# A change to a kernel

A Trainium2 kernel in Tile. Each change is traced through the code before it is run; then its result is given, and at the end why.

## The inputs

From the reference program:

~~~python
D_MODEL = 1024
BATCH = 1
SEQ = 256
DEPTH = 2
HEAD_DIM = 64
A_HEADS = 4
IDX_HEADS = 8
IDX_DIM = 64
DSA_TOPK_MAX = 256
DSA_IDX_SCALE = (IDX_HEADS ** -0.5) * (IDX_DIM ** -0.5)
B_HEADS = 4
MOBA_BLOCK = 256
MOBA_TOPK = 3
MOBA_Q_CHUNK = 64
C_HEADS = 8
Q_BLOCK = 128
D_FF = 2816
ROPE_THETA = 10000.0
RMS_EPS = 1e-6
A_WIDTH = A_HEADS * HEAD_DIM
B_WIDTH = B_HEADS * HEAD_DIM
C_WIDTH = C_HEADS * HEAD_DIM
MIX_WIDTH = A_WIDTH + B_WIDTH + C_WIDTH
IN_SIZES = (A_WIDTH, HEAD_DIM, HEAD_DIM, IDX_HEADS * IDX_DIM, IDX_DIM, IDX_HEADS,
            B_WIDTH, B_WIDTH, B_WIDTH,
            C_WIDTH, C_WIDTH, C_WIDTH, C_HEADS, C_WIDTH)
IN_WIDTH = sum(IN_SIZES)
kernel_name = "hybrid_dsa_moba_fox_macaron"
_drawn_inputs = setup_inputs
def setup_inputs(seed: int = 0) -> dict:
    key = jax.random.key(seed)
    ks = jax.random.split(key, 24)
    def w(k, shape, fan_in):
        return jax.random.normal(k, shape, jnp.float32) * (fan_in ** -0.5)
    def gain(k, shape):
        return 1.0 + 0.05 * jax.random.normal(k, shape, jnp.float32)
    return {
        "x": jax.random.normal(ks[0], (BATCH, SEQ, D_MODEL), jnp.float32),
        "ffn1_norm": gain(ks[1], (DEPTH, D_MODEL)),
        "ffn1_w_gate": w(ks[2], (DEPTH, D_MODEL, D_FF), D_MODEL),
        "ffn1_w_up": w(ks[3], (DEPTH, D_MODEL, D_FF), D_MODEL),
        "ffn1_w_down": w(ks[4], (DEPTH, D_FF, D_MODEL), D_FF),
        "mix_norm": gain(ks[5], (DEPTH, D_MODEL)),
        "w_in": w(ks[6], (DEPTH, D_MODEL, IN_WIDTH), D_MODEL),
        "forget_bias": jax.random.uniform(ks[7], (DEPTH, C_HEADS), jnp.float32, 1.0, 4.0),
        "a_q_norm": gain(ks[8], (DEPTH, HEAD_DIM)),
        "a_k_norm": gain(ks[9], (DEPTH, HEAD_DIM)),
        "b_q_norm": gain(ks[10], (DEPTH, HEAD_DIM)),
        "b_k_norm": gain(ks[11], (DEPTH, HEAD_DIM)),
        "c_q_norm": gain(ks[12], (DEPTH, HEAD_DIM)),
        "c_k_norm": gain(ks[13], (DEPTH, HEAD_DIM)),
        "w_out": w(ks[14], (DEPTH, MIX_WIDTH, D_MODEL), MIX_WIDTH),
        "ffn2_norm": gain(ks[15], (DEPTH, D_MODEL)),
        "ffn2_w_gate": w(ks[16], (DEPTH, D_MODEL, D_FF), D_MODEL),
        "ffn2_w_up": w(ks[17], (DEPTH, D_MODEL, D_FF), D_MODEL),
        "ffn2_w_down": w(ks[18], (DEPTH, D_FF, D_MODEL), D_FF),
    }
def setup_inputs(seed=0):
    import zlib
    import numpy as np
    out = dict(_drawn_inputs(seed))
    spreads = {}
    factors = {'a_q_norm': 6.051,
     'a_k_norm': 5.381,
     'b_q_norm': 6.539,
     'b_k_norm': 7.018,
     'c_q_norm': 6.051,
     'c_k_norm': 5.632}
    for name, (base, spread) in spreads.items():
        noise = np.random.default_rng([zlib.crc32(name.encode()), seed]).standard_normal(out[name].shape)
        drawn = base * np.exp(spread * noise) if base else spread * noise
        out[name] = __import__('jax').numpy.asarray(drawn.astype(out[name].dtype))
    for name, factor in factors.items():
        out[name] = (out[name] * factor).astype(out[name].dtype)
    return out
~~~

## The kernel

This version passes the check below. Parts that the changes do not touch are left out, as marked.

~~~python
import itertools
from contextlib import ExitStack
import numpy as np
import concourse.bass as bass
import concourse.tile as tile
from concourse import mybir
from concourse._compat import with_exitstack
F32 = mybir.dt.float32
F32R = mybir.dt.float32r
I32 = mybir.dt.int32
AF = mybir.ActivationFunctionType
ALU = mybir.AluOpType
AX = mybir.AxisListType
PSUM = bass.MemoryType.PSUM
P = 128
S = 256
D = 1024
KT = D // P
DFF = 2816
NF = DFF // P
DEPTH = 2
HD = 64
TOPK = 64
EPS = 1e-6
NEG = -1e30
IDX_SCALE = (8 ** -0.5) * (64 ** -0.5)
RSQRT_MAGIC = 1597463007.0 - (1 << 22) - (1 << 30)
RAW_BUFS = 5
SPLIT_BUFS = 8
HID_BUFS = 6
DOWN_LAG = 4
WARM = 6
BRIDGE = 3
P_BUFS = 4
EARLY = "Q S q m0 e0 m1 e1 m2 e2 b0 b1 m3 B0 B1 e3 j"
AC_ORDER = """
# ... lines 37 to 42 left out
B_TURN, A_ROPE, B_STEP, A_ROOT, A_TURN, SUMS_STEP, TOP_STEP, A_STEP = 18, 18, 20, 21.3, 28.5, 21, 15, 30
CHUNKS = [
# ... lines 45 to 53 left out
OUT_ORDER = [2, 3, 0, 1, 4, 5, 6, 7]
class Weights:
    def __init__(self, tc, raw_pool, split_pool):
        self.nc = tc.nc
        self.raw_pool, self.split_pool = raw_pool, split_pool
        self.raws, self.units = [], []
        self.raw_tiles, self.split_tiles, self.srcs = {}, {}, {}
        self.left = []
        self.by_hand = 0
        self.n_dma = self.n_raw_done = self.n_split = self.n_low = self.n_used = 0
    def add_raw(self, shape, parts):
        self.raws.append((shape, parts))
        self.left.append(0)
        return len(self.raws) - 1
    def add_unit(self, raw, view, n, shape):
        self.units.append((raw, view, n, shape))
        self.left[raw] += 1
    def issue(self):
        while self.n_dma < len(self.raws) and self.n_dma < self.n_raw_done + RAW_BUFS:
            shape, parts = self.raws[self.n_dma]
            n = shape[0] * shape[1]
            t = self.raw_pool.tile([P, 2048], F32, name="raw", tag="raw")
            self.raw_tiles[self.n_dma] = t[:, :n].rearrange("p (a b) -> p a b", a=shape[0])
            if self.n_dma >= self.by_hand:
                for i in range(len(parts)):
                    self.load(self.n_dma, i)
            self.n_dma += 1
    def load(self, raw, i):
        at, src = self.raws[raw][1][i]
        self.nc.sync.dma_start(self.raw_tiles[raw][at], src)
    def pump(self, count=1, low=None):
        for _ in range(count):
            if self.n_split - self.n_used >= SPLIT_BUFS - 1:
                return
            if self.n_split < len(self.units):
                self.high()
            if self.n_low < self.n_split - (self.n_split < len(self.units)):
                self.low(low)
    def high_tiles(self):
        raw, view, n, shape = self.units[self.n_split]
        src = view(self.raw_tiles[raw])
        h = self.split_pool.tile([P, 1024], F32R, name="wh", tag="wh")
        l = self.split_pool.tile([P, 1024], F32R, name="wl", tag="wl")
        hv = h[:, :n].rearrange("p (a b) -> p a b", a=shape)
        lv = l[:, :n].rearrange("p (a b) -> p a b", a=shape)
        self.split_tiles[self.n_split] = (hv, lv)
        self.srcs[self.n_split] = src
        self.n_split += 1
        return src, hv, lv
    def high(self):
        src, hv, _ = self.high_tiles()
        self.nc.scalar.copy(hv, src)
    def low(self, engine=None):
        hv, lv = self.split_tiles[self.n_low]
        (engine or self.nc.vector).tensor_tensor(lv, self.srcs[self.n_low], hv.bitcast(F32), op=ALU.subtract)
        self.low_done()
    def low_done(self):
        del self.srcs[self.n_low]
        raw = self.units[self.n_low][0]
        self.n_low += 1
        self.left[raw] -= 1
        if self.left[raw] == 0:
            self.n_raw_done += 1
            self.issue()
    def unit(self, i):
        assert self.n_low > i
        return self.split_tiles[i]
    def take(self):
        while self.n_low <= self.n_used:
            self.low()
        r = self.split_tiles.pop(self.n_used)
        self.n_used += 1
        return r
@with_exitstack
def kernel_body(ctx: ExitStack, tc: tile.TileContext, x, ffn1_norm, ffn1_w_gate, ffn1_w_up, ffn1_w_down,
# ... lines 129 to 131 left out
    cp = ctx.enter_context(tc.tile_pool(name="cp", bufs=1))
    raw_pool = ctx.enter_context(tc.tile_pool(name="raw", bufs=RAW_BUFS))
    split_pool = ctx.enter_context(tc.tile_pool(name="split", bufs=SPLIT_BUFS))
    xp = ctx.enter_context(tc.tile_pool(name="xp", bufs=1))
    hp = ctx.enter_context(tc.tile_pool(name="hp", bufs=HID_BUFS))
    tp = ctx.enter_context(tc.tile_pool(name="tp", bufs=9))
    sm = ctx.enter_context(tc.tile_pool(name="sm", bufs=4))
    at = ctx.enter_context(tc.tile_pool(name="at", bufs=1))
    pp = ctx.enter_context(tc.tile_pool(name="pp", bufs=4))
    psum = ctx.enter_context(tc.tile_pool(name="psum", bufs=4, space=PSUM))
    dp = ctx.enter_context(tc.tile_pool(name="dp", bufs=1, space=bass.MemoryType.DRAM))
    ctx.enter_context(tc.manual_schedule())
    V, A, G, T = nc.vector, nc.scalar, nc.gpsimd, nc.tensor
    def bank(tag):
        return psum.tile([P, 512], F32, name="ps_" + tag, tag=tag)
    def turn(ps, i, src):
        for e, b in enumerate(ps):
            r = slice(64 * e, 64 * e + 64)
            T.transpose(b[:, 64 * i:64 * i + 64], src[r], ident[r, r])
    def turned(ps, dst, copies):
        for e, copy in enumerate(copies):
            d = dst[..., 64 * e:64 * e + 64]
            n = 64
            for k in d.shape[1:-1]:
                n *= k
            src = ps[e][:, :n]
            if len(d.shape) == 3:
                src = src.rearrange("p (b j) -> p b j", j=64)
            else:
                src = src.rearrange("p (a b j) -> p a b j", a=d.shape[1], j=64)
            copy(d, src)
    def by_block(ap):
        return ap.rearrange("p h (t c) -> p (h t) c", c=P)
    def tmp(n):
        return tp.tile([P, 512], F32, name="tmp", tag="tmp")[:, :n]
    trunk = xp.tile([P, 2, D], F32, name="trunk")
    cst = cp.tile([P, 384], F32, name="cst")
    ident = cp.tile([P, P], F32, name="ident")
    rows, more_rows = tmp(P)[:16], tmp(P)[:32]
    gT = cp.tile([P, 48], F32, name="gT")
    def load_gains(to, g, eng):
        eng.dma_start(to, g.rearrange("l (k p) -> (l k) p", p=P))
    def turn_gains():
        ps = bank("gu")
        T.transpose(ps[:, :16], rows, ident[:16, :16])
        V.tensor_copy(gT[:, 0:16], ps[:, :16])
    ones = cp.tile([P, P], F32, name="ones")
    G.memset(ones, 1.0)
    minus_half = cp.tile([P, 32], F32, name="minus_half")
    G.memset(minus_half, -0.5)
    G.affine_select(out=ident, in_=ones, pattern=[[-1, P]], compare_op=ALU.is_equal, fill=0.0, base=0,
                    channel_multiplier=1)
    def load_x(mp):
        cols = slice(256 * mp, 256 * mp + 256)
        nc.sync.dma_start(trunk[:, :, cols], x[0].rearrange("(t p) d -> p t d", p=P)[:, :, cols])
    load_x(0)
    load_gains(rows, ffn1_norm, nc.scalar)
    A.activation(tmp(P), ones, AF.Exp)
    def head_gains(l):
        gb = at.tile([P, 4, HD], F32, name="gb", tag="sg")
        for i, g in enumerate((a_q_norm, a_k_norm, b_q_norm, b_k_norm)):
            nc.sync.dma_start(gb[:, i], bass.AP(tensor=g.tensor, offset=g.offset + l * HD, ap=[[0, P], [1, HD]]))
        return gb
    W = Weights(tc, raw_pool, split_pool)
    def add_ffn(wg, wu, wd, first=False):
        gsrc, usrc, dsrc = (w.rearrange("(k p) c -> p k c", p=P) for w in (wg, wu, wd))
        rid = {}
        def half(kind, i):
            j = i // 2
            if (kind, j) not in rid:
                if kind == "d":
                    rid[kind, j] = W.add_raw((2, D), [(np.s_[:], dsrc[:, 2 * j:2 * j + 2, :])])
                else:
                    src = gsrc if kind == "g" else usrc
                    src = src[:, :, 256 * j:256 * j + 256]
                    cuts = [np.s_[:]]
                    if first and j < 2:
                        cuts = ([np.s_[:, 0:2], np.s_[:, 2:4], np.s_[:, 4:8]],
                                [np.s_[:, :, 0:P], np.s_[:, :, P:2 * P]])[j]
                    rid[kind, j] = W.add_raw((KT, 256), [(c, src[c]) for c in cuts])
            o = i % 2
            if kind == "d":
                W.add_unit(rid[kind, j], lambda r, o=o: r[:, o:o + 1, :], D, 1)
            elif first and j == 0:
                W.add_unit(rid[kind, j], lambda r, o=o: r[:, 4 * o:4 * o + 4], D, 4)
            else:
                W.add_unit(rid[kind, j], lambda r, o=o: r[:, :, o * P:(o + 1) * P], D, KT)
        for f in range(NF):
            half("g", f)
            half("u", f)
            if f == NF - 1:
                half("d", f - 1 - DOWN_LAG)
            if DOWN_LAG <= f != NF - 2:
                half("d", f - DOWN_LAG)
        for k in range(NF - DOWN_LAG, NF):
            half("d", k)
    def add_mixer(wi, wo):
        isrc = wi.rearrange("(k p) c -> p k c", p=P)
        osrc = wo.rearrange("(k p) c -> p k c", p=P)
        for _, cols in CHUNKS:
            n = sum(c[1] for c in cols)
            for hf in range(2):
                r = W.add_raw((4, n), [(np.s_[:, :, o:o + w], isrc[:, 4 * hf:4 * hf + 4, c:c + w])
                                       for c, w, o in cols])
                for i in range(2):
                    W.add_unit(r, lambda r, i=i: r[:, 2 * i:2 * i + 2, :], 2 * n, 2)
        for j in range(0, 8, 2):
            k0 = OUT_ORDER[j]
            r = W.add_raw((2, D), [(np.s_[:], osrc[:, k0:k0 + 2, :])])
            for i in range(2):
                W.add_unit(r, lambda r, i=i: r[:, i:i + 1, :], D, 1)
    for l in range(DEPTH):
        add_ffn(ffn1_w_gate[l], ffn1_w_up[l], ffn1_w_down[l], l == 0)
        add_mixer(w_in[l], w_out[l])
        add_ffn(ffn2_w_gate[l], ffn2_w_up[l], ffn2_w_down[l])
    W.by_hand = 4
# ... lines 248 to 264 left out
    W.issue()
    fb = cp.tile([P, DEPTH, 8], F32, name="fb")
    gc = cp.tile([P, 2, DEPTH], F32, name="gc")
    def load_small():
        nc.sync.dma_start(cst, const)
        nc.sync.dma_start(fb, bass.AP(tensor=forget_bias.tensor, offset=forget_bias.offset,
                                      ap=[[0, P], [8, DEPTH], [1, 8]]))
        for i, g in enumerate((c_q_norm, c_k_norm)):
            for e in range(2):
                nc.sync.dma_start(gc[HD * e:HD * (e + 1), i], g.rearrange("l d -> d l"))
    future = cst[:, 0:P]
    cs = cst[:, P:3 * P].rearrange("p (t c) -> p t c", t=2)
    causal = cp.tile([P, 3 * P], F32, name="causal")
    cqa = [at.tile([P, 8, HD], F32, name=f"cqa{t}", tag=f"cqa{t}") for t in range(2)]
    cka = [at.tile([P, 8, HD], F32, name=f"cka{t}", tag=f"cka{t}") for t in range(2)]
    va = [at.tile([P, 8, HD], F32, name=f"va{t}", tag=f"va{t}") for t in range(2)]
    lf = at.tile([P, 2, 8], F32, name="lf", tag="lf")
    sums_of = dp.tile([8, S], F32, name="sums_of")
    vA = [at.tile([P, HD], F32, name=f"vA{t}", tag=f"vA{t}") for t in range(2)]
    vB = [at.tile([P, 4, HD], F32, name=f"vB{t}", tag=f"vB{t}") for t in range(2)]
    def mm(o, l, r, start, stop):
        T.matmul(o, l, r, start=start, stop=stop, skip_group_check=True)
    def mm3(o, lhs, rhs, start, stop):
        mm(o, lhs[0], rhs[0], start, False)
        mm(o, lhs[0], rhs[1], False, False)
        mm(o, lhs[1], rhs[0], False, stop)
    def rsqrt(dst, src, per, n, tag):
        y = sm.tile([P, 32], F32, name="y_" + tag, tag="y_" + tag, bufs=1)[:, :n]
        V.tensor_scalar(dst, src, per, EPS, op0=ALU.mult, op1=ALU.add)
        G.tensor_tensor(y, dst, minus_half[:, :n], op=ALU.pow)
        return y
    class Norm:
        def __init__(self, which, l):
            self.col = 16 * which + 8 * l
            self.x = xp.tile([P, KT, 2, S], F32R, name="xhl", tag="xhl")
            self.h, self.l = self.x[:, :, 0], self.x[:, :, 1]
            self.ss = sm.tile([P, 4], F32, name="ss4", tag="ss4")
        def high(self, m, src):
            A.activation(self.h[:, m], src, AF.Copy, scale=gT[:, self.col + m:self.col + m + 1])
        def low(self, m, src):
            V.scalar_tensor_tensor(self.l[:, m], src, gT[:, self.col + m:self.col + m + 1],
                                   self.h[:, m].bitcast(F32), op0=ALU.mult, op1=ALU.subtract)
        def turn(self, mp):
            ps = bank("acc").rearrange("p (m s) -> p m s", m=2)
            for t in range(2):
                for i in range(2):
                    T.transpose(ps[:, i, t * P:(t + 1) * P], trunk[:, t, (2 * mp + i) * P:(2 * mp + i + 1) * P], ident)
            return ps
        def half(self, c):
            ps = [self.turn(2 * c + i) for i in range(2)]
            srcs = [(4 * c + i, ps[i // 2][:, i % 2]) for i in range(4)]
            for m, src in srcs:
                self.high(m, src)
            for m, src in srcs:
                self.low(m, src)
            for t in range(2):
                self.squares(t, c)
        def squares(self, t, c):
            A.activation(tmp(512), trunk[:, t, 512 * c:512 * c + 512], AF.Square,
                         accum_out=self.ss[:, 2 * c + t:2 * c + t + 1])
        def sums(self):
            a = sm.tile([P, 2], F32, name="msq", tag="msq")
            V.tensor_tensor(a, self.ss[:, 0:2], self.ss[:, 2:4], op=ALU.add)
            self.r = rsqrt(a, a, 1.0 / D, 2, "n")
        def broadcast(self, more=False):
            ps = bank("acc")
            for t in range(2):
                T.transpose(ps[:, t * P:(t + 1) * P], self.r[:, t:t + 1].to_broadcast([P, P]), ident)
            if more:
                T.transpose(ps[:, S:S + 32], more_rows, ident[:32, :32])
            self.rb = xp.tile([P, S], F32, name="rb", tag="rb")
            A.copy(self.rb, ps[:, :S])
            if more:
                A.copy(gT[:, 16:48], ps[:, S:S + 32])
    def tokens(o, q, hid, w, start, stop, cols=slice(0, 512)):
        t, c = q % 2, q // 2
        mm3(o, [h[:, t * P:(t + 1) * P] for h in hid], [v[:, 0, 512 * c + cols.start:512 * c + cols.stop] for v in w],
            start, stop)
    def residual(q, ps, factor, cols=slice(0, 512)):
        t, c = q % 2, q // 2
        d = trunk[:, t, 512 * c + cols.start:512 * c + cols.stop]
        V.scalar_tensor_tensor(d, ps, factor, d, op0=ALU.mult, op1=ALU.add)
        return d
    def ffn(norm, nxt, aside=None, first=False):
        hid = {}
        def down(k):
            w = W.take()
            for q in range(4):
                tokens(acc[q], q, hid[k], w, k == 0, False)
            del hid[k]
        def finish(ks):
            ws = [(k, W.take()) for k in ks]
            dst = out[0].rearrange("(t p) d -> p t d", p=P)
            for q in range(4):
                for c in ((0, 512),) if q < 3 else ((0, 256), (256, 512)):
                    c = slice(*c)
                    o = bank("gu")[:, :S] if c.start else acc[q][:, c]
                    if c.start:
                        residual(q, acc[q][:, c], 0.25, c)
                    for k, w in ws:
                        tokens(o, q, hid[k], w, c.start > 0 and k == ks[0], k == ks[-1], c)
                    d = residual(q, o, 0.25, c)
                    at = 512 * (q // 2) + c.start
                    nc.sync.dma_start(dst[:, q % 2, at:at + c.stop - c.start], d)
        class Pair:
            def __init__(self, ws=None):
                self.ws = ws or [[[v[:, k] for k in range(KT)] for v in W.take()] for _ in range(2)]
                self.ps = [bank("gu").rearrange("p (a b) -> p a b", a=2) for _ in range(2)]
            def wide(self, ks):
                for w, ps in zip(self.ws, self.ps):
                    for k in ks:
                        mm(ps, w[0][k], norm.x[:, k], k == 0, False)
            def narrow(self, ks):
                for w, ps in zip(self.ws, self.ps):
                    for k in ks:
                        mm(ps[:, 0], w[1][k], norm.h[:, k], False, k == KT - 1)
            def swapped(self, between):
                for w, ps in zip(self.ws, self.ps):
                    for k in range(KT):
                        mm(ps[:, 0], w[1][k], norm.h[:, k], k == 0, False)
                between()
                for w, ps in zip(self.ws, self.ps):
                    for k in range(KT):
                        mm(ps, w[0][k], norm.x[:, k], False, k == KT - 1)
                return self.ps
            def both(self, ks=range(KT)):
                self.wide(ks)
                self.narrow(ks)
                return self.ps
        def summed(ps):
            o = tmp(S)
            A.copy(o, ps[:, 1])
            V.tensor_tensor(o, ps[:, 0], o, op=ALU.add)
            return o
        def gated(t_):
            V.tensor_tensor(t_, t_, norm.rb, op=ALU.mult)
            th = tmp(S)
            A.activation(th, t_, AF.Tanh, scale=0.5)
            return t_, th
        def hidden(f, t_, th, u, pumps=1):
            late = f >= NF - 2
            V.tensor_tensor(t_, u, t_, op=ALU.mult)
            hh = hp.tile([P, S], F32R, name="hh", tag="hh")
            hl = hp.tile([P, S], F32R, name="hl", tag="hl")
            (V.tensor_copy if late else A.copy)(hh, t_)
            if not late:
                W.pump(pumps)
            V.tensor_tensor(hl, t_, hh.bitcast(F32), op=ALU.subtract)
            if late:
                W.pump(pumps)
            hid[f] = (hh, hl)
        def silu(t_, th):
            V.scalar_tensor_tensor(t_, th, 1.0, t_, op0=ALU.add, op1=ALU.mult)
            V.tensor_tensor(t_, t_, norm.rb, op=ALU.mult)
        def opening():
            low = [W.high_tiles() for _ in range(2)]
            p0, p1 = (Pair([[[v[:, k, f * P:(f + 1) * P] for k in range(4)] for v in (h, l)] for _, h, l in low])
                      for f in range(2))
            def split(i, m, high, E):
                src, h, l = low[i]
                ks = slice(2 * m, 2 * m + 2)
                high(h[:, ks], src[:, ks])
                E.tensor_tensor(l[:, ks], src[:, ks], h[:, ks].bitcast(F32), op=ALU.subtract)
            def wide(i, k):
                for p in (p0, p1):
                    mm(p.ps[i], p.ws[i][0][k], norm.x[:, k], k == 0, False)
            def narrow(i, k):
                for p in (p0, p1):
                    mm(p.ps[i][:, 0], p.ws[i][1][k], norm.h[:, k], False, False)
            def turn(mp):
                ps = []
                for m in (2 * mp, 2 * mp + 1):
                    ps.append(bank("acc")[:, :S])
                    for t in range(2):
                        T.transpose(ps[-1][:, t * P:(t + 1) * P], trunk[:, t, m * P:(m + 1) * P], ident)
                return ps
            def parts(mp, ps):
                for i in range(2):
                    norm.high(2 * mp + i, ps[i])
                for i in range(2):
                    norm.low(2 * mp + i, ps[i])
            def squares(c):
                for t in range(2):
                    norm.squares(t, c)
            xT = turn(0)
            warm_up(BRIDGE)
            for m in range(2):
# ... lines 452 to 457 left out
                if m:
                    xT = turn(2)
                for k in ks:
                    narrow(0, k)
                if m:
                    squares(0)
                    parts(2, xT)
                xT = turn(2 * m + 1)
                for k in ks:
                    wide(1, k)
# ... lines 468 to 470 left out
            for _ in range(2):
                W.low_done()
                W.take()
            src, h, _ = W.high_tiles()
            G.tensor_copy(h, src)
# ... lines 476 to 478 left out
            squares(1)
            high = [W.take() for _ in range(2)]
            for f, p in enumerate((p0, p1)):
                for w, u in zip(p.ws, high):
                    for part, v in zip(w, u):
                        part.extend(v[:, k, f * P:(f + 1) * P] for k in range(4))
            return p0, p1
        lo, hi = range(KT // 2), range(KT // 2, KT)
        if first:
            p0, p1 = opening()
        else:
            p0, p1 = Pair(), Pair()
            p0.wide(lo)
            norm.half(1)
            p0.narrow(lo)
            p1.both(lo)
        W.pump()
        norm.sums()
        (g0, u0), (g1, u1) = p0.both(hi), p1.ps
        W.pump()
        g0, u0 = summed(g0), summed(u0)
        W.pump()
        p1.wide(hi)
        norm.broadcast(first)
        p1.narrow(hi)
        W.pump()
        t_, th = gated(g0)
        if not first:
            W.pump()
        silu(t_, th)
        hidden(0, t_, th, u0, int(not first))
        acc = [bank("acc") for _ in range(4)]
        for f in range(1, NF):
            last = f == NF - 1
            def lagging():
                if DOWN_LAG <= f != NF - 2:
                    down(f - DOWN_LAG - last)
            if f == 1:
                g, u = g1, u1
            elif f % 2:
                g, u = Pair().swapped(lagging)
            else:
                p = Pair()
                p.wide(range(KT))
                lagging()
                p.narrow(range(KT))
                g, u = p.ps
            if last:
                W.pump()
            low_first = first and f == 1
            g = summed(g)
            if low_first:
                W.low()
            if not last:
                u = summed(u)
            t_, th = gated(g)
            if last:
                W.low()
                down(f - DOWN_LAG)
            else:
                if low_first:
                    W.high()
                else:
                    W.pump()
                if f == 1:
                    lagging()
                if f >= DOWN_LAG:
                    W.pump()
            silu(t_, th)
            hidden(f, t_, th, summed(u) if last else u, 3 if last else 1 + (first and f in (2, 3)))
            if f == 4 and first:
                load_small()
            if f == 8 and aside:
                aside()
        ks = list(range(NF - DOWN_LAG, NF))
        return tail(acc, hid, ks, 0.25, nxt) if nxt else finish(ks)
    def tail(acc, rhs, ks, factor, make_norm):
        nxt = make_norm()
        ws = dict(zip(ks, [W.take() for _ in ks]))
        for q in range(4):
            for k in ks:
                tokens(acc[q], q, rhs[k], ws[k], False, k == ks[-1])
            residual(q, acc[q], factor)
            if q == 2:
                nxt.half(0)
        W.pump()
        return nxt
    tab = at.tile([P, 4, 2, 2, HD], F32, name="tab")
    gq = at.tile([P, HD], F32, name="gq")
    def mixer_tables(l):
        gb = head_gains(l)
        for i in range(4):
            g = gb[:, i]
            if i % 2 == 0:
                G.tensor_scalar(gq, g, HD ** -0.5, None, op0=ALU.mult)
                g = gq
            gs = g[:, None, :].to_broadcast([P, 2, HD])
            G.tensor_tensor(tab[:, i, 0], cs[:, :, 0:64], gs, op=ALU.mult)
            G.tensor_tensor(tab[:, i, 1, :, 0:32], cs[:, :, 64:96], gs[:, :, 32:64], op=ALU.mult)
            G.tensor_tensor(tab[:, i, 1, :, 32:64], cs[:, :, 96:128], gs[:, :, 0:32], op=ALU.mult)
    def mixer(l, norm, nxt):
        side, count = [], itertools.count()
        step = [0]
        def at_step(n, fn):
            side.append((n, next(count), fn))
        def run_side():
            due = sorted(x for x in side if x[0] <= step[0])
            for x in due:
                x[2]()
            side[:] = [x for x in side if x[0] > step[0]]
        def heads(ap, n):
            return ap.rearrange("p (h d) -> p h d", h=n)
        def rope(x, ta, tb, E=G):
            n = x.shape[1]
            bc = lambda a: a[:, None, :].to_broadcast([P, n, a.shape[1]])
            b = tp.tile([P, S], F32, name="swapped", tag="swapped", bufs=2)
            b = heads(b[:, :n * HD], n)
            G.tensor_tensor(b[:, :, 0:32], x[:, :, 32:64], bc(tb[:, 0:32]), op=ALU.mult)
            G.tensor_tensor(b[:, :, 32:64], x[:, :, 0:32], bc(tb[:, 32:64]), op=ALU.mult)
            E.tensor_tensor(x, x, bc(ta), op=ALU.mult)
            E.tensor_tensor(x, x, b, op=ALU.add)
        def scale_heads(dst, x, rs):
            n = dst.shape[1]
            wide = x.to_broadcast([P, n, HD]) if x.shape[1] < n else x
            G.tensor_tensor(dst, wide, rs[:, :, None].to_broadcast([P, n, HD]), op=ALU.mult)
        def squares(ps, t, n):
            sq = tmp(64 * n)
            A.activation(sq, ps, AF.Square, scale=norm.r[:, t:t + 1])
            return heads(sq, n)
        def square_sums(ss, sq):
            V.tensor_reduce(ss, sq, axis=AX.X, op=ALU.add)
        def head_rs(ss, n, tag):
            return rsqrt(ss, ss, 1.0 / HD, n, tag)
        def minus(rs, n, tag):
            m = sm.tile([P, 32], F32, name="minus_" + tag, tag="minus_" + tag, bufs=1)[:, :n]
            G.tensor_scalar(m, rs, -1.0, None, op0=ALU.mult)
            return m
        def evac(dst, ps, t, scale=None):
            A.activation(dst, ps, AF.Copy, scale=norm.r[:, t:t + 1])
        def pairs_T(dst, *xs):
            ps = [bank("acc") for _ in range(2)]
            i = itertools.count()
            for x in xs:
                for j in range(0, x[0].shape[1], P):
                    for t in range(2):
                        turn(ps, next(i), x[t][:, j:j + P])
            turned(ps, by_block(dst), (A.copy, A.copy))
        def products(bs, cols, q, k, start):
            for e, b in enumerate(bs):
                rows_ = slice(HD * e, HD * (e + 1))
                mm(b[:, cols], q[rows_], k[rows_], start, True)
        st = {}
        def post_iq(ps):
            rot = [[hp.tile([P, S], F32, name="iqr", tag="hl") for _ in range(2)] for t in range(2)]
            for t in range(2):
                for jj in range(2):
                    evac(rot[t][jj], ps[t][:, jj * S:(jj + 1) * S], t)
                    rope(heads(rot[t][jj], 4), cs[:, t, 0:64], cs[:, t, 64:128], V)
            def turn_iq():
                st["iqT"] = at.tile([P, 4, S], F32, name="iqT", tag="kT")
                pairs_T(st["iqT"], *[[rot[t][jj] for t in range(2)] for jj in range(2)])
            at_step(9, turn_iq)
        def post_ib(ps):
            ss = sm.tile([P, 2, 4], F32, name="ssbq", tag="ss")
            st["iw"] = at.tile([P, 2, 8], F32, name="iw", tag="iw")
            fg = at.tile([P, 2, 8], F32, name="fg", tag="fg")
            la = at.tile([P, 2, 8], F32, name="la", tag="la")
            small = [at.tile([P, 80], F32, name=f"ix{t}", tag=f"ix{t}") for t in range(2)]
            rot = [hp.tile([P, S], F32, name="bqr", tag="hl") for _ in range(2)]
            ikd = [at.tile([P, 2, HD], F32, name=f"ikd{t}", tag=f"kd{t}") for t in range(2)]
# ... lines 649 to 658 left out
            for t in range(2):
                evac(rot[t], ps[t][:, 72:328], t)
                sq.append(squares(ps[t][:, 72:328], t, 4))
                rope(heads(rot[t], 4), tab[:, 2, 0, t], tab[:, 2, 1, t])
            def bq_norm():
                for t in range(2):
                    square_sums(ss[:, t], sq[t])
                st["rb"] = minus(head_rs(ss.rearrange("p t h -> p (t h)"), 8, "bq"), 8, "b")
            at_step(9, bq_norm)
            st["bq"] = rot
            def log_sigmoid():
                A.activation(la, fg, AF.Abs)
                A.activation(la, la, AF.Exp, scale=-1.0)
                A.activation(la, la, AF.Ln, bias=1.0)
                A.activation(small[0][:, 0:1], ones[:, 0:1], AF.Exp)
            at_step(SUMS_STEP - 3, log_sigmoid)
            def forget():
                V.scalar_tensor_tensor(lf, fg, 0.0, la, op0=ALU.min, op1=ALU.subtract)
            at_step(SUMS_STEP - 2, forget)
            st["ikT"] = at.tile([P, 1, S], F32, name="ikT", tag="qs")
            def turn_ik():
                ps = bank("acc")[:, :S]
                for t in range(2):
                    T.transpose(ps[:, t * P:(t + 1) * P], ikd[t].rearrange("p a b -> p (a b)"), ident)
                A.copy(st["ikT"][:, 0], ps)
            at_step(10, turn_ik)
            def index(t):
                n = P * (t + 1)
                per = 4 // (t + 1)
                bs = [[bank("acc") for _ in range(2)] for _ in range(t + 1)]
                for j in range(4):
                    i = j % per
                    products(bs[j // per], slice(i * n, (i + 1) * n), st["iqT"][:, j, t * P:(t + 1) * P],
                             st["ikT"][:, 0, :n], i == 0)
                sc = st["score"][t]
                for g, pair in enumerate(bs):
                    rl = [tmp(512) for _ in pair]
                    for r, b in zip(rl, pair):
# ... lines 697 to 702 left out
            def index_begin():
                st["score"] = [at.tile([P, P * (t + 1)], F32, name=f"score{t}", tag=f"score{t}") for t in range(2)]
                st["cmask"] = [causal[:, 0:P], causal[:, P:]]
            at_step(10, index_begin)
            at_step(11, lambda: index(1))
            at_step(B_TURN - 0.1, lambda: index(0))
            def topk(t):
                m8 = sm.tile([P, 8], F32, name="m8", tag="m8")
                V.max(out=m8, in_=st["score"][t])
                V.match_replace(out=st["score"][t], in_to_replace=m8, in_values=st["score"][t], imm_value=-3e38)
            def amask():
                am = at.tile([P, 3 * P], F32, name="amask", tag="amask")
                V.tensor_scalar(am[:, P:2 * P], st["score"][1][:, 0:P], -2e38, None, op0=ALU.is_gt)
                for t in range(2):
                    V.scalar_tensor_tensor(am[:, 2 * t * P:(2 * t + 1) * P], st["score"][t][:, t * P:(t + 1) * P],
                                           -2e38, future, op0=ALU.is_gt, op1=ALU.max)
                V.tensor_scalar(am, am, NEG, None, op0=ALU.mult)
                st["amask"] = am
            for r in range(TOPK // 8):
                at_step(TOP_STEP + 2 * r, lambda: topk(1))
                at_step(TOP_STEP + 4 + 1.4 * r, lambda: topk(0))
            at_step(A_STEP - 0.5, amask)
            def cumsum():
                b = bank("acc")[:8, :S]
                for t in range(2):
                    T.transpose(b[:, t * P:(t + 1) * P], lf[:, t], ident)
                st["sums"] = tmp(S)[:8]
                V.tensor_tensor_scan(st["sums"], ones[:8, 0:1].to_broadcast([8, S]), b, 0.0, op0=ALU.mult,
                                     op1=ALU.subtract)
            def sums_out():
                nc.sync.dma_start(sums_of, st["sums"])
            def sums_in():
                low, high = (at.tile([P, 4, 2, P], F32, name="later" + k, tag=k) for k in ("kT", "later"))
                first = tab.rearrange("p a b t d -> p (a b t d)").rearrange("p (h c) -> p h c", c=P)
                st["later"], st["first"] = (low, high), first
                src = sums_of
                for dst, h, n in ((first, 0, P), (low, 0, S), (high, 4, S)):
                    to = dst.rearrange("p h b c -> p h (b c)") if n == S else dst
                    k = to.shape[1]
                    nc.sync.dma_start(to, bass.AP(tensor=src.tensor, offset=src.offset + h * S,
                                                    ap=[[0, P], [S, k], [1, n]]))
# ... lines 744 to 746 left out
            for i in range(2):
                at_step(A_STEP - 2, lambda i=i: causal_part(i))
        def causal_part(i):
            x = st["first"][:, 2 * i:2 * i + 4] if i % 2 == 0 else st["later"][i // 2][:, :, 1]
            (V if i > 1 else G).tensor_tensor(x, x, causal[:, None, 0:P].to_broadcast([P, 4, P]), op=ALU.add)
        def post_a(ps):
            ss = sm.tile([P, 2, 5], F32, name="ssa", tag="ss")
            rot = [hp.tile([P, S], F32, name="aqr", tag="hl") for _ in range(2)]
            ak = [at.tile([P, 1, HD], F32, name=f"ak{t}", tag=f"ak{t}") for t in range(2)]
            akd = [at.tile([P, 2, HD], F32, name=f"akd{t}", tag=f"kd{t}") for t in range(2)]
            sq = []
            for t in range(2):
                evac(rot[t], ps[t][:, :256], t)
                evac(ak[t][:, 0], ps[t][:, 256:320], t)
                evac(vA[t], ps[t][:, 320:384], t)
                sq.append(squares(ps[t][:, :320], t, 5))
            def a_rope(t):
                rope(heads(rot[t], 4), tab[:, 0, 0, t], tab[:, 0, 1, t])
                rope(ak[t], tab[:, 1, 0, t], tab[:, 1, 1, t])
            for t in range(2):
                at_step(A_ROPE + t, lambda t=t: a_rope(t))
            def a_norm():
                for t in range(2):
                    square_sums(ss[:, t], sq[t])
                rs = head_rs(ss.rearrange("p t h -> p (t h)"), 10, "a")
                for t in range(2):
                    scale_heads(akd[t], ak[t], rs[:, 5 * t + 4:5 * t + 5])
                st["ra"] = minus(rs, 10, "a")
            at_step(A_ROOT, a_norm)
            def a_turn():
                st["aT"] = at.tile([P, 3, S], F32, name="aT", tag="qs")
                for dst, xs in ((st["aT"][:, 0:2], [[r[:, P * j:P * (j + 1)] for r in rot] for j in range(2)]),
                                (st["aT"][:, 2:3], [[d.rearrange("p a b -> p (a b)") for d in akd]])):
                    ps = bank("acc")[:, :S * len(xs)]
                    for j, x in enumerate(xs):
                        for t in range(2):
                            T.transpose(ps[:, S * j + P * t:S * j + P * (t + 1)], x[t], ident)
                    A.copy(dst, ps.rearrange("p (j s) -> p j s", s=S))
            at_step(A_TURN, a_turn)
        def post_b(ps):
            ss = sm.tile([P, 2, 4], F32, name="ssbk", tag="ss")
            rot = [hp.tile([P, S], F32, name="bkr", tag="hl") for _ in range(2)]
            sq = []
            for t in range(2):
                evac(rot[t], ps[t][:, :256], t)
                evac(vB[t], heads(ps[t][:, 256:512], 4), t)
                sq.append(squares(ps[t][:, :256], t, 4))
                rope(heads(rot[t], 4), tab[:, 3, 0, t], tab[:, 3, 1, t])
            def bk_norm():
                for t in range(2):
                    square_sums(ss[:, t], sq[t])
                rs = head_rs(ss.rearrange("p t h -> p (t h)"), 8, "bk")
                for t in range(2):
                    x = heads(rot[t], 4)
                    scale_heads(x, x, rs[:, 4 * t:4 * t + 4])
            def bk_turn():
                st["bT"] = at.tile([P, 4, S], F32, name="bT", tag="kT")
                pairs_T(st["bT"], st["bq"], rot)
            at_step(13, bk_norm)
            at_step(B_TURN, bk_turn)
            def qk_b(kind, h):
                return st["bT"][:, h // 2], st["bT"][:, 2 + h // 2]
            st["B"] = run_heads([("B", h) for h in range(4)], qk_b, lambda i, fn: at_step(B_STEP + i, fn))
        c_ss = at.tile([P, 2, 2, 8], F32, name="c_ss", tag="c_ss")
        def c_sums(i, dst, ps, when):
            sq = []
            for t in range(2):
                evac(dst[t], heads(ps[t], 8), t)
                sq.append(squares(ps[t], t, 8))
            def sums():
                for t in range(2):
                    square_sums(c_ss[:, i, t], sq[t])
                rs = head_rs(c_ss[:, i].rearrange("p t h -> p (t h)"), 16, "ck" if i == 0 else "cq")
                for t in range(2):
                    scale_heads(dst[t], dst[t], rs[:, 8 * t:8 * t + 8])
            at_step(when, sums)
        def post_ck(ps):
            c_sums(0, cka, ps, 20.3)
        def post_cq(ps):
            c_sums(1, cqa, ps, 25)
        def post_cv(ps):
            for t in range(2):
                evac(va[t], heads(ps[t], 8), t)
        def post_cg(ps):
            st["cg"] = ps
        def half_root():
            st["hr"] = sm.tile([P, 2], F32, name="hr", tag="hr")
            V.tensor_scalar(st["hr"], norm.r, 0.5, None, op0=ALU.mult)
        at_step(5, half_root)
        def tanh():
            ps, hr = st.pop("cg"), st["hr"]
            sg = at.tile([P, 2, 512], F32, name="sg", tag="sg")
            for t in range(2):
                A.activation(sg[:, t], ps[t], AF.Tanh, scale=hr[:, t:t + 1])
            st["sg"] = sg
        def run_heads(hs, qk, emit=None):
# ... lines 843 to 846 left out
            def scores(p):
                kind, h = hs[2 * p]
                q, k = qk(kind, h)
                pair = bs[2 * p], bs[2 * p + 1] = [bank("gu" if kind == "C" or kind == "A" and p else "acc") for _ in range(2)]
                for cols, qs, ks in blocks:
                    products(pair, cols, q[:, qs], k[:, ks], cols.start == 0)
            def masks(i):
# ... lines 854 to 861 left out
                nm = sm.tile([P, 2], F32, name="nm", tag="nm")
# ... lines 863 to 870 left out
            def exps(i):
                s, nm = pj[i]
                p = pp.tile([P, 3 * P], F32, name="p", tag="p", bufs=P_BUFS)
                if i // 2 not in sums:
                    sums[i // 2] = sm.tile([P, 2, 2], F32, name="sums", tag="ri")
                for t, c in enumerate((slice(0, P), slice(P, 3 * P))):
                    A.activation(p[:, c], s[:, c], AF.Exp, bias=nm[:, t:t + 1], scale=-1.0,
                                 accum_out=sums[i // 2][:, t, i % 2:i % 2 + 1])
                pj[i] = p
            def roots(p):
                r = sums[p]
                V.reciprocal(r, r)
                if p in divided:
                    return
                wide[p] = tmp(S).rearrange("p (t e d) -> p t e d", t=2, e=2)
                (G if emit else V).tensor_copy(wide[p], r[:, :, :, None].to_broadcast([P, 2, 2, HD]))
            def divide(i, eng=A):
                for t, c in enumerate((slice(0, P), slice(P, 3 * P))):
                    x, r = pj[i][:, c], sums[i // 2][:, t, i % 2:i % 2 + 1]
                    if eng is A:
                        A.activation(x, x, AF.Copy, scale=r)
                    else:
                        eng.tensor_scalar(x, x, r, None, op0=ALU.mult)
            def flip(p, ps=None):
                ps = flipped[p] = ps or [bank(tag) for _ in range(2)]
                for e in range(2):
                    x = pj.pop(2 * p + e)
                    for j in range(3):
                        turn(ps, 3 * e + j, x[:, j * P:(j + 1) * P])
                if p in wide:
                    r = wide.pop(p).rearrange("p t e d -> p t (e d)")
                    for t in range(2):
                        turn(ps, 6 + t, r[:, t])
            def spread(p):
                both = pp.tile([P, 8, P], F32, name="pT", tag="pT", bufs=2)
# ... lines 906 to 916 left out
            def values(p):
                kind, h = hs[2 * p]
                b = op[p] = bank(tag)[:, :S]
                ds = pt.pop(p)
                for t in range(2):
                    qs = slice(t * P, S)
                    for j, d in enumerate(ds):
                        v = vA[t] if kind == "A" else (vB if kind == "B" else va)[t][:, h + j]
                        mm(b[HD * j:HD * (j + 1), qs], v, d[:, 2 * t * P:2 * P + t * P], t == 0, t == 1)
            def outT(p):
# ... lines 927 to 933 left out
                if k < 6:
                    hh = hp.tile([P, S], F32R, name="oh", tag="hh")
                    hl = hp.tile([P, S], F32R, name="ol", tag="hl")
                else:
                    both = tp.tile([P, 512], F32R, name="ohl", tag="tmp")
# ... lines 939 to 944 left out
            def low(p):
                hl, o, hh, eng = high.pop(p)
                eng.tensor_tensor(hl, o, hh.bitcast(F32), op=ALU.subtract)
# ... lines 948 to 955 left out
        def qk_ac(kind, h):
            if kind == "A":
                return st["aT"][:, h // 2], st["aT"][:, 2]
            return late_sb[:, 0, h // 2], late_sb[:, 1, h // 2]
        hs = [("A", h) for h in range(4)] + [("C", h) for h in range(8)]
        scores, masks, exps, roots, divide, flip, spread, values, outT = run_heads(hs, qk_ac)
        def both_scores(_):
            for fn in (scores, st["B"][0]):
                for p in range(2):
                    fn(p)
        todo = dict(S=both_scores, D=divide, d=lambda i: divide(i, V), s=scores, m=masks, e=exps, n=roots, F=flip, y=spread, v=values, o=outT,
                    Q=lambda _: W.high(), q=lambda _: W.high(), j=lambda _: W.low(),
                    b=lambda p: st["B"][1](p), B=lambda p: st["B"][2](p), T=lambda _: tanh(), w=causal_part)
        def do(text):
            for word in text.split():
                todo[word[0]](int(word[1:] or 0))
# ... lines 972 to 998 left out
        acc = [bank("acc") for _ in range(4)]
        late_sb = xp.tile([P, 3, 4, S], F32, name="cT", tag="xhl")
        st["gate"] = late_sb[:, 2]
        after = {}
        first = W.n_used
        def left(j):
            for q in range(2):
                tokens(acc[q], q, oT[OUT_ORDER[j]], W.unit(first + j), j == 0, j == 7)
        def right(j):
            w = W.take()
            for q in range(2, 4):
                tokens(acc[q], q, oT[OUT_ORDER[j]], w, j == 0, j == 7)
        def last_right(q):
            if q == 2:
                after["units"] = [W.take() for _ in range(3)]
            for j, w in zip(range(5, 8), after["units"]):
                tokens(acc[q], q, oT[OUT_ORDER[j]], w, False, j == 7)
            residual(q, acc[q], 1.0)
        def c_T(g):
            for i, src in enumerate((cqa, cka)):
                flat = [x.rearrange("p h d -> p (h d)") for x in src]
                for j in range(2):
                    for t in range(2):
                        turn(acc[2:], 4 * i + 2 * j + t, flat[t][:, (2 * g + j) * P:(2 * g + j + 1) * P])
        def c_out(g):
            for i in range(2):
                d = late_sb[:, i, 2 * g:2 * g + 2].rearrange("p h (t c) -> p (h t) c", c=P)
                for e in range(2):
                    to = d[..., HD * e:HD * (e + 1)]
                    src = acc[2 + e][:, S * i:S * (i + 1)].rearrange("p (b j) -> p b j", j=HD)
                    if i:
                        (A.copy if e else V.tensor_copy)(to, src)
                    elif e:
                        A.activation(to, src, AF.Copy, scale=gc[:, 0, l:l + 1])
                    else:
                        V.tensor_scalar(to, src, gc[:, 0, l:l + 1], None, op0=ALU.mult)
        def gate_T(_):
            for j in range(4):
                for t in range(2):
                    turn(acc[2:], 2 * j + t, st["sg"][:, t, j * P:(j + 1) * P])
        def gate_out(_):
            turned(acc[2:], by_block(late_sb[:, 2]),
                   (lambda d, src: V.tensor_scalar(d, src, 0.5, 0.5, op0=ALU.mult, op1=ALU.add),
                    lambda d, src: A.activation(d, src, AF.Copy, bias=0.5, scale=0.5)))
        def residuals(_):
            for q in range(2):
                residual(q, acc[q], 1.0)
            after["norm"] = nxt()
        def norm_T(_):
            after["ps"] = [after["norm"].turn(i) for i in range(2)]
        def norm_out(_):
            n, ps = after["norm"], after["ps"]
            for m in range(4):
                n.high(m, ps[m // 2][:, m % 2])
            for m in range(4):
                n.low(m, ps[m // 2][:, m % 2])
            for t in range(2):
                n.squares(t, 0)
# ... lines 1057 to 1061 left out
    def before_mixer(l):
        if l == 0:
            V.memset(causal[:, P:2 * P], 0.0)
            for t in range(2):
                V.tensor_scalar(causal[:, 2 * t * P:(2 * t + 1) * P], future, NEG, None, op0=ALU.mult)
            V.tensor_tensor(gc[:, 0], gc[:, 0], gc[:, 1], op=ALU.mult)
            V.tensor_scalar(gc[:, 0], gc[:, 0], HD ** -0.5, None, op0=ALU.mult)
        mixer_tables(l)
    warm = bank("gu")
    def warm_up(n, begin=False):
        for i in range(n):
            mm(warm[:, :P], ones, ones, begin and i == 0, i == n - 1)
# ... lines 1074 to 1080 left out
_INS = ["x", "ffn1_norm", "ffn1_w_gate", "ffn1_w_up", "ffn1_w_down", "mix_norm", "w_in", "forget_bias",
        "a_q_norm", "a_k_norm", "b_q_norm", "b_k_norm", "c_q_norm", "c_k_norm", "w_out",
        "ffn2_norm", "ffn2_w_gate", "ffn2_w_up", "ffn2_w_down"]
def _constants(np):
    inv = (1.0 / np.power(10000.0, np.arange(0, HD, 2, dtype=np.float64) / HD)).astype(np.float32)
    ang = np.arange(S, dtype=np.float32)[:, None] * inv[None, :]
    c, s = np.cos(ang), np.sin(ang)
    rot = np.concatenate([c, c, -s, s], axis=1).astype(np.float32).reshape(2, P, P)
    i = np.arange(P)
    return np.ascontiguousarray(np.concatenate([i[None, :] > i[:, None], rot[0], rot[1]], axis=1), dtype=np.float32)
def kernel(**inputs):
# ... lines 1092 to 1096 left out
    for name in _INS + ["const"]:
        a = _constants(np) if name == "const" else np.ascontiguousarray(inputs[name])
        arrays[f"in_{name}_dram"] = a
        args.append(nc.dram_tensor(f"in_{name}_dram", a.shape, mybir.dt.from_np(a.dtype),
                                   kind="ExternalInput").ap())
    args.append(nc.dram_tensor("out_0_dram", (1, S, D), F32, kind="ExternalOutput").ap())
# ... lines 1103 to 1107 left out
~~~

## The check

Each version is built for the chip and then run in the instruction-level simulator with its race detector on. The run must end, and the outputs must be finite and agree with the reference within bounds. A version can fail by a data race, a semaphore race, a deadlock, NaN or inf, wrong values, a read of memory that it has not written, or a refusal by the build. The simulator fills memory that was never written with NaN and refuses most reads of bytes that still belong to an earlier tile. Tile gives a tile its slot at its first write; tiles of one tag take their slots in the order in which the code first writes them, while other ready work may be reordered; a deadlock over slots is found when the kernel is built. The race detector takes semaphore waits and drains, with what follows from them, as order. Queue order serves between TensorE's matmuls and transposes, except in the row-tile case below; on another engine it does not order a compute instruction's write after an earlier compute instruction's read, whatever the distance. It also counts as data races, when nothing orders them, two engines on one PSUM bank and 32-partition quadrant, reads included; two matmuls from different row tiles of one tiling mode into one bank and quadrant; and two Pool instructions in which different Q7 cores both read or both write the same 16 partitions, the cores being counted from each operand's start partition. A wait on an engine's compute instruction covers its earlier compute instructions. Most reads of SBUF or PSUM bytes last written under another tensor's name are refused, padding included.

## Change 1, to the kernel above

~~~diff
--- before.py
+++ after.py
@@ -283,7 +283,12 @@
     vA = [at.tile([P, HD], F32, name=f"vA{t}", tag=f"vA{t}") for t in range(2)]
     vB = [at.tile([P, 4, HD], F32, name=f"vB{t}", tag=f"vB{t}") for t in range(2)]
     def mm(o, l, r, start, stop):
-        T.matmul(o, l, r, start=start, stop=stop, skip_group_check=True)
+        return T.matmul(o, l, r, start=start, stop=stop, skip_group_check=True)
+    flag = cp.tile([P, 1], F32, name="flag")
+    def depend(ins, on):
+        tc.add_manual_dep(ins.ins, on.ins.name,
+                          mybir.DependencyInfo(mybir.DependencyClass.Sync, mybir.DependencyReason.DATA),
+                          reason="two row halves write one bank in turn")
     def mm3(o, lhs, rhs, start, stop):
         mm(o, lhs[0], rhs[0], start, False)
         mm(o, lhs[0], rhs[1], False, False)
@@ -347,6 +352,27 @@
         return d
     def ffn(norm, nxt, aside=None, first=False):
         hid = {}
+        class Down:
+            def __init__(self, k):
+                self.k, self.w = k, W.take()
+            def phase(self, n):
+                k, first = self.k, n
+                for i in range(2):
+                    for j, (a, b) in enumerate(((0, 0), (0, 1), (1, 0))):
+                        for e in range(2):
+                            q = i + 2 * ((e + k + n) % 2)
+                            t, c = q % 2, q // 2
+                            r = slice(64 * e, 64 * e + 64)
+                            ins = mm(acc[q], hid[k][a][r, t * P:(t + 1) * P],
+                               self.w[b][r, 0, 512 * c:512 * c + 512], k == 0 and n == 0 and j == 0, False)
+                            if first:
+                                depend(ins, self.over)
+                                first = False
+                if n:
+                    del hid[k]
+                else:
+                    self.over = G.memset(flag, 0.0)
+                    depend(self.over, ins)
         def down(k):
             w = W.take()
             for q in range(4):
@@ -510,18 +536,24 @@
         acc = [bank("acc") for _ in range(4)]
         for f in range(1, NF):
             last = f == NF - 1
-            def lagging():
+            lag = f - DOWN_LAG - last
+            behind = []
+            def lagging(n):
                 if DOWN_LAG <= f != NF - 2:
-                    down(f - DOWN_LAG - last)
+                    if n == 0:
+                        behind.append(Down(lag))
+                    behind[0].phase(n)
             if f == 1:
                 g, u = g1, u1
             elif f % 2:
-                g, u = Pair().swapped(lagging)
+                g, u = Pair().swapped(lambda: lagging(0))
+                lagging(1)
             else:
                 p = Pair()
                 p.wide(range(KT))
-                lagging()
+                lagging(0)
                 p.narrow(range(KT))
+                lagging(1)
                 g, u = p.ps
             if last:
                 W.pump()
@@ -540,8 +572,6 @@
                     W.high()
                 else:
                     W.pump()
-                if f == 1:
-                    lagging()
                 if f >= DOWN_LAG:
                     W.pump()
             silu(t_, th)
~~~

### Trace

1. The diff, hunk by hunk.
- Hunk 1: `mm` returns its instruction; new SBUF tile `flag` [128, 1] in pool `cp`; `depend` adds a Sync edge.
- Hunk 2: class `Down`; `__init__` calls `W.take()`; `phase(n)` issues 12 matmuls with 64-partition operands (`r`) into the four `acc` banks; phase 0 ends with `G.memset(flag, 0.0)` behind its last matmul; the first matmul of phase 1 depends on that memset.
- Hunk 3: `lagging(n)` builds `Down(lag)` and runs phase 0 inside the gate/up matmuls and phase 1 after them.
- Hunk 4: the `f == 1` call of `lagging()` is removed.

2. Which bank each matmul writes. `q = i + 2 * ((e + k + n) % 2)`.
- k=0, n=0: i=0 gives e=0 → acc[0], e=1 → acc[2]; i=1 gives e=0 → acc[1], e=1 → acc[3].
- k=0, n=1: e=0 → acc[2], acc[3]; e=1 → acc[0], acc[1].
- k=1, n=0: e=0 → acc[2], acc[3]; e=1 → acc[0], acc[1].
- k=1, n=1: e=0 → acc[0], acc[1]; e=1 → acc[2], acc[3].
- k=2, n=0: as k=0, n=0.
Within one phase each bank sees one row half only. From phase 0 to phase 1 of one k every bank changes half. From phase 1 of k to phase 0 of k+1 the parity k+1 is the same, so each bank keeps its half.

3. Is the product complete? Each q receives e=0 and e=1 once over the two phases, each with the three terms (0,0), (0,1), (1,0) of `mm3`. `t, c = q % 2, q // 2` and the column slices match `tokens`. The left operand is [64, 128], the right [64, 512], the output [128, 512] fp32, one bank. Both operands start at partition 64e; the Trainium skill, TensorE: Matmul & The Clock Gate, gives the row tile from that start partition and allows 0 and 64. The sum over 128 rows is whole.

4. Start flags. `k == 0 and n == 0 and j == 0` holds for four matmuls: (i=0,e=0), (i=0,e=1), (i=1,e=0), (i=1,e=1), that is acc[0], acc[2], acc[1], acc[3]. Each is the first write to its bank and covers all 512 columns and 128 partitions. Everything later accumulates. One start per bank, placed first.

5. Which k run. f=4..19 give lag 0..15; f=20 is skipped by `f != NF - 2`; f=21 gives 21-4-1=16, then the old full-row `down(17)`; `tail` or `finish` takes 18..21. At f=1 the removed call had `DOWN_LAG <= f` false, so it issued nothing and no wait leaves with it. `W.take()` is called at the point where `down` called it, after the two takes of `Pair`, so the unit order is kept.

6. Phase 0 against phase 1 of one k: rows 0-63 and rows 64-127 write the same bank. The Trainium skill, PSUM — Partial Sum Buffer, warns that different row tiles must not write one bank together and that software must synchronise them. What orders them? `depend(self.over, ins)` makes the memset wait on the last matmul of phase 0 (`ins` keeps its last loop value: i=1, j=2, e=1). `first = n` is 1 in phase 1, so the first matmul waits on the memset. The argument order in `depend`: `ins.ins` is the instruction handed over, `on.ins.name` the one named. With the memset handed over and the earlier matmul named, the edge makes the later instruction depend on the earlier; both calls use this same form. A wait on a TensorE instruction covers its earlier ones, so the memset follows all 12 of phase 0. The wait sits on the TensorE queue before the first matmul of phase 1; the same TensorE page states that matmuls start and end in program order, and `tc.manual_schedule()` is entered for the whole body, so the other 11 come behind that wait. The pair is closed by the two `depend` lines.

7. Across k. acc[0] sees: k=0 phase 0 rows 0-63; k=0 phase 1 rows 64-127; k=1 phase 0 rows 64-127; k=1 phase 1 rows 0-63; k=2 phase 0 rows 0-63. Each change of half falls between phase 0 and phase 1 of one k. For k=1: its memset waits on the last matmul of k=1 phase 0, which covers k=0 phase 1 too. Same-half writes are the same row tile and queue order serves. At the skipped f=20 nothing writes `acc`; k=15 phase 1 has parity 0 and k=16 phase 0 has parity 0, so the halves agree over the gap.

8. After k=16: `down(17)` writes all four banks with 128-row operands. Those are another tiling mode than the 64-row ones, and the check counts only row tiles of one mode. Between the two, `summed` and `gated` run but order nothing for TensorE by themselves; `down(17)` reads hid[17], long finished. The closing fact is the tiling-mode wording of the check together with TensorE queue order. The gate/up matmuls in between write `gu` banks only.

9. Deadlock? The chain is TensorE → GpSimd memset → TensorE. GpSimd instructions ahead of the memset in program order are `rsqrt`'s pow at the start of `ffn` and `mixer_tables` at f=8 (`aside`). These wait on `head_gains` DMAs, `cst` and earlier mixer readers, all issued earlier in the program, none on a phase 1 matmul. Both new edges point backwards in program order, so no cycle arises from them.

10. Slots. hid[k] and the weight unit are now read until phase 1, still inside trip f and before `summed(g)`. `hidden(f)` needs an `hh`/`hl` slot of six: at f=21 live tiles are 17..20 plus the new one, with 16 freed by `lagging(1)` and 17 by `down(17)`, both earlier. No `W.pump()` lies between `lagging(0)` and `lagging(1)`; the one for `last` follows. A split tile written later waits for readers that precede it in the program. `del hid[k]` happens only at n=1.

11. `flag`. Written only by GpSimd memsets, never read, SBUF, fp32: legal. Successive memsets write the same bytes: memset k → first matmul of phase 1 of k → later matmuls → last of phase 0 of k+1 → memset k+1, a chain of waits. Its neighbours on GpSimd, such as those of `mixer_tables` on `tab` and `gq`, touch other tiles, each from partition 0. It adds 32 bytes per partition; the SBUF total is not formed here, as lines of run_heads and post_ib are partly left out.

12. Weighing. The products, start flags and unit order hold by steps 3 to 5; no cycle was found. The riskiest new access is the phase 1 write from the other row half into each `acc` bank, closed by `depend(self.over, ins)` and `depend(ins, self.over)`, with the `k` term in the parity closing the step between trips. Residual risks, in order: a row-tile race if the edge covers less than traced, then a build refusal of 64-row float32r operands, on which the Trainium skill does not say. The forecast is a pass.

Verdict before the run: it passes the check (chance of passing: 73 in 100).

### Result

The version passed the check.

## Why change 1 passed

A near version failed with a data race:

~~~text
PsumBankConflict: PSUM bank conflict (core 0): PE WRITE(ps_acc_344) and the earlier PE WRITE(ps_acc_344) both use PSUM bank 6, partitions 0-31, and nothing orders them: the earlier instruction is PE instruction #179 and engine PE is only synchronized with PE instructions through #125. PSUM collision: two Tensor Engine matmuls from different row tiles (stationary operands at SBUF partitions 64 and 0, tiling mode 64x128) write the same PSUM bank quadrant (partitions 0-127 and 0-127) without ordering. The PE array runs different row tiles of one tiling mode concurrently; on trn2 this is NRT error 1004 (PSUM_COLLISION) at 4 or more fp32 columns per matmul and silently wrong sums at 1-2 columns.
[cut]
~~~

From that version to this one (the hunks that bear on the fault; one other is left out):

~~~diff
--- before.py
+++ after.py
@@ -284,5 +284,10 @@
     vB = [at.tile([P, 4, HD], F32, name=f"vB{t}", tag=f"vB{t}") for t in range(2)]
     def mm(o, l, r, start, stop):
-        T.matmul(o, l, r, start=start, stop=stop, skip_group_check=True)
+        return T.matmul(o, l, r, start=start, stop=stop, skip_group_check=True)
+    flag = cp.tile([P, 1], F32, name="flag")
+    def depend(ins, on):
+        tc.add_manual_dep(ins.ins, on.ins.name,
+                          mybir.DependencyInfo(mybir.DependencyClass.Sync, mybir.DependencyReason.DATA),
+                          reason="two row halves write one bank in turn")
     def mm3(o, lhs, rhs, start, stop):
         mm(o, lhs[0], rhs[0], start, False)
@@ -348,14 +353,29 @@
     def ffn(norm, nxt, aside=None, first=False):
         hid = {}
+        class Down:
+            def __init__(self, k):
+                self.k, self.w = k, W.take()
+            def phase(self, n):
+                k, first = self.k, n
+                for i in range(2):
+                    for j, (a, b) in enumerate(((0, 0), (0, 1), (1, 0))):
+                        for e in range(2):
+                            q = i + 2 * ((e + k + n) % 2)
+                            t, c = q % 2, q // 2
+                            r = slice(64 * e, 64 * e + 64)
+                            ins = mm(acc[q], hid[k][a][r, t * P:(t + 1) * P],
+                               self.w[b][r, 0, 512 * c:512 * c + 512], k == 0 and n == 0 and j == 0, False)
+                            if first:
+                                depend(ins, self.over)
+                                first = False
+                if n:
+                    del hid[k]
+                else:
+                    self.over = G.memset(flag, 0.0)
+                    depend(self.over, ins)
         def down(k):
             w = W.take()
-            for i in range(4):
-                for j, (a, b) in enumerate(((0, 0), (0, 1), (1, 0))):
-                    for e in range(2):
-                        q = (i + 2 * e) % 4
-                        t, c = q % 2, q // 2
-                        r = slice(64 * e, 64 * e + 64)
-                        mm(acc[q], hid[k][a][r, t * P:(t + 1) * P], w[b][r, 0, 512 * c:512 * c + 512],
-                           k == 0 and i < 2 and j == 0, False)
+            for q in range(4):
+                tokens(acc[q], q, hid[k], w, k == 0, False)
             del hid[k]
         def finish(ks):
@@ -517,16 +537,22 @@
         for f in range(1, NF):
             last = f == NF - 1
-            def lagging():
+            lag = f - DOWN_LAG - last
+            behind = []
+            def lagging(n):
                 if DOWN_LAG <= f != NF - 2:
-                    down(f - DOWN_LAG - last)
+                    if n == 0:
+                        behind.append(Down(lag))
+                    behind[0].phase(n)
             if f == 1:
                 g, u = g1, u1
             elif f % 2:
-                g, u = Pair().swapped(lagging)
+                g, u = Pair().swapped(lambda: lagging(0))
+                lagging(1)
             else:
                 p = Pair()
                 p.wide(range(KT))
-                lagging()
+                lagging(0)
                 p.narrow(range(KT))
+                lagging(1)
                 g, u = p.ps
             if last:
~~~

The change splits the lagging down-projections (k = 0..16) into 64-row matmuls, so every `acc` bank is written from rows 0-63 and from rows 64-127. The rule comes from the Trainium skill, PSUM — Partial Sum Buffer, and from the message: different row tiles of one tiling mode must not write one bank and quadrant without ordering; TensorE queue order does not serve.

The near version used `q = (i + 2 * e) % 4`: acc[0] gets e=0 at i=0 and e=1 at i=2, with no wait between. The message names stationary operands at partitions 64 and 0, mode 64x128, on `ps_acc_344`; that is a pair of this kind, though the message does not say which of the four `acc` tiles it is.

Here `q = i + 2 * ((e + k + n) % 2)` gives each bank one half per phase. The half changes only from phase 0 to phase 1. `depend(self.over, ins)` puts the memset behind the last matmul of phase 0, and `depend(ins, self.over)` puts the first matmul of phase 1 behind the memset. The `k` term keeps the half from phase 1 of k to phase 0 of k+1, where no edge exists.

The kernel before the change used 128-row operands in `tokens`; its row-split `turn` gives each half its own bank. Behaviour on a chip: not run.

The trace in hindsight. The forecast was right. Step 6 decided it, with step 7 closing the passage between trips; both name the hazard the near version hit. These two details are false, and neither touches the verdict. Step 10 counts hid[17] as live at `hidden(21)`, but `down(17)` has already freed it, so the live tiles are 18..20 plus the new one. Step 9's list of GpSimd instructions ahead of the memset is incomplete: it omits printed ones such as `G.tensor_copy(h, src)` in `opening` and, for later calls of `ffn`, the mixer's `rope` and `scale_heads`. The bank table of step 2, the four starts of step 4 and the lags 0..15, 16 of step 5 recount correctly. Step 9 ("none on a phase 1 matmul") and the list of GpSimd neighbours in steps 9 and 11 rested partly on left-out lines of `opening` and the mixer. The result settles the edge direction, the acceptance of 64-row float32r operands, the SBUF space, and the hand-over to the full-row `down(17)` in step 8, for the build and simulator only.

To carry over. When a change splits accumulating matmuls into row halves, list for each PSUM bank the sequence of row tiles across inner loops and across trips, and find a real semaphore wait or an explicit drain at every point where the half changes.
